# A change to a kernel

A Trainium2 kernel in raw Bass. Each change is traced through the code before it is run; then its result is given, and at the end why.

## The inputs

From the reference program:

~~~python
D_MODEL = 1024
BATCH = 1
SEQ = 1024
DEPTH = 1
HEAD_DIM = 64
RWKV_HEADS = 8
RWKV_WIDTH = RWKV_HEADS * HEAD_DIM
DECAY_LORA = 32
AAA_LORA = 32
ATTN_HEADS = 8
ATTN_WIDTH = ATTN_HEADS * HEAD_DIM
MIX_WIDTH = RWKV_WIDTH + ATTN_WIDTH
Q_RANK = 256
KV_RANK = 128
IDX_HEADS = 4
IDX_DIM = 64
TOPK_MAX = 256
Q_BLOCK = 128
NORM_EPS = 1e-6
LN_EPS = 1e-5
GN_EPS = 64e-5
SHIFT_SIZES = [RWKV_WIDTH, RWKV_WIDTH, RWKV_WIDTH, DECAY_LORA, AAA_LORA]
SHIFT_COLS = sum(SHIFT_SIZES)
IN_SIZES = [SHIFT_COLS, RWKV_WIDTH, Q_RANK, KV_RANK, IDX_DIM, IDX_HEADS, ATTN_WIDTH]
IN_COLS = sum(IN_SIZES)
SHIFT_SPLITS = np.cumsum(SHIFT_SIZES)[:-1].tolist()
IN_SPLITS = np.cumsum(IN_SIZES)[:-1].tolist()
DEPTH_2 = 2
MLA_HEADS = 4
QK_NOPE = 128
QK_ROPE = 64
V_HEAD = 128
Q_RANK_2 = 384
KV_RANK_2 = 256
ROPE_THETA = 10000.0
HG_HEADS = 4
HG_KEY = 128
HG_VAL = 128
HG_CHUNK = 64
MLA_WIDTH = MLA_HEADS * V_HEAD
HG_WIDTH = HG_HEADS * HG_VAL
HG_FDIM = HG_HEADS * HG_KEY
DENSE_FF = 2816
def setup_inputs(seed=0):
    out = dict(first_inputs(seed))
    for name, value in second_inputs(seed + 1).items():
        if name != "x":
            out[name + "_2"] = value
    return out
def setup_inputs(seed=0):
    import zlib
    import numpy as np
    out = dict(_drawn_inputs(seed))
    spreads = {}
    factors = {'k_k': 3.022,
     'kv_norm_g': 3.813,
     'kidx_g': 3.337,
     'kidx_b': 4.185,
     'q_a_norm_2': 4.445,
     'kv_a_norm_2': 3.872,
     'hg_lower_bounds_2': 6.107,
     'hg_out_norm_2': 4.143,
     'ffn_norm_2': 2.842}
    for name, (base, spread) in spreads.items():
        noise = np.random.default_rng([zlib.crc32(name.encode()), seed]).standard_normal(out[name].shape)
        drawn = base * np.exp(spread * noise) if base else spread * noise
        out[name] = __import__('jax').numpy.asarray(drawn.astype(out[name].dtype))
    for name, factor in factors.items():
        out[name] = (out[name] * factor).astype(out[name].dtype)
    return out
~~~

## The kernel

This version passes the check below. Parts that the changes do not touch are left out, as marked.

~~~python
import math
from contextlib import ExitStack
import numpy as np
import concourse.bass as bass
from concourse import mybir
F32 = mybir.dt.float32
F32R = mybir.dt.float32r
I32 = mybir.dt.int32
U32 = mybir.dt.uint32
ALU = mybir.AluOpType
ACT = mybir.ActivationFunctionType
AX = mybir.AxisListType.X
T = 1024
D = 1024
P = 128
NT = T // P
KD = D // P
HALF = 512
NEG = -1.0e30
TAKEN = -3.0e38
CH = 64
NCH = T // CH
LEVELS = 6
TOPK = 256
# ... lines 25 to 31 stand in the diff
_n = 0
for _name, _w in (("norm_g", 8), ("mu", 13), ("w0", 4), ("a0", 4), ("k_k", 4), ("k_a", 4), ("r_k", 4),
                  ("gn_g", 4), ("gn_b", 4), ("q_norm_g", 2), ("kv_norm_g", 1), ("kidx_g", 1), ("kidx_b", 1),
                  ("mix0", 8), ("mix1", 8), ("ffn0", 8), ("ffn1", 8), ("qa0", 3), ("qa1", 3),
                  ("kva0", 2), ("kva1", 2), ("hgn0", 1), ("hgn1", 1), ("lb0", 4), ("lb1", 4), ("inv", 1)):
# ... lines 37 to 47 left out
class Links:
    def __init__(self, eng, sem, base=0):
        self.eng, self.sem, self.base, self.n = eng, sem, base, 0
    def __call__(self, ins):
        self.n += 1
        ins.then_inc(self.sem, 1)
        self.eng.wait_ge(self.sem, self.base + self.n)
class Core:
    def __init__(self, nc, dram, ctx):
        self.nc, self.dram, self.ctx = nc, dram, ctx
        self.ps = ctx.enter_context(nc.psum_tensor("ps", [P, 8, HALF], F32))
# ... lines 59 to 61 left out
    def settle(self, eng):
        eng.sem_inc(self.passed, 1)
    def c(self, name, p0=0, p1=P):
        o, w = CST[name]
        return self.cst[p0:p1, o:o + w]
    def v(self, name, j, p0=0, p1=P):
        o, _ = VEC[name]
# ... lines 69 to 72 left out
class Stage:
    def __init__(self, core, name):
        self.nc, self.name, self.stack, self.sems = core.nc, name, ExitStack(), []
    def sem(self, name):
        s = self.nc.alloc_semaphore(f"{self.name}_{name}")
        self.sems.append(s)
        return s
    def sb(self, name, shape, dt=F32):
        return self.stack.enter_context(self.nc.sbuf_tensor(f"{self.name}_{name}", shape, dt))
    def end(self):
        self.nc.clear_and_free_semaphores(self.sems)
        self.nc.all_engine_barrier()
        self.stack.close()
# ... lines 86 to 90 left out
def pairs(eng, count, body, first=0):
# ... lines 92 to 104 left out
    st = Stage(core, "const")
    loaded = st.sem("loaded")
    with nc.Block("const") as block:
        @block.sync
        def _(sp):
            sp.dma_start(core.cst[:, :], d["constants"]).then_inc(loaded, 16)
            sp.dma_start(core.vec[:, :], d["vectors"]).then_inc(loaded, 16)
            sp.wait_ge(loaded, 32)
    st.end()
def norm_transpose(core, name, x, xT, gain, source=None):
    nc = core.nc
    st = Stage(core, name)
    parts = xT if isinstance(xT, tuple) else None
    whole = st.sb("whole", [P, 2, KD, P]) if parts else None
    made, rounded, rested = st.sem("made"), st.sem("rounded"), st.sem("rested")
# ... lines 120 to 122 left out
    xs = st.sb("scaled", [P, 2, D])
    loaded = [st.sem(f"loaded{i}") for i in range(NT)]
    summed, mean, root, inverse = st.sem("summed"), st.sem("mean"), st.sem("root"), st.sem("inverse")
    scaled, turned, placed = st.sem("scaled"), st.sem("turned"), st.sem("placed")
# ... lines 127 to 130 left out
            def _(sp):
                for b in range(NT):
                    sp.dma_start(x[:, b, :], source[b * P:(b + 1) * P, :]).then_inc(loaded[b], 16)
# ... lines 134 to 189 left out
                    last = nc.tensor.transpose(ps4[:, b % 2, k, :], xs[:, b % 2, k * P:(k + 1) * P], core.c("eye"))
                last.then_inc(turned, 1)
    st.end()
def gemm_t(core, name, weights, count, kb, xT, dest, first=0, func=ACT.Copy):
    nc = core.nc
    st = Stage(core, name)
    w = st.sb("w", [P, 2, kb * P])
    loaded = [st.sem("loaded0"), st.sem("loaded1")]
    product, psum_free = st.sem("product"), st.sem("psum_free")
# ... lines 199 to 223 left out
        def _(act):
            act.sem_inc(psum_free, 2)
            def one(n, u, i):
                act.wait_ge(product, n + 1)
                nc.scalar.activation(dest(n), core.ps[:, 2 * u:2 * u + 2, :].rearrange("p a n -> p (a n)"),
                                     func).then_inc(psum_free, 1)
            pairs(act, count, one)
# ... lines 231 to 233 left out
    st = Stage(core, name)
    raw = st.sb("raw", [P, 2, KD * P])
    high = st.sb("high", [P, 2, KD * P], F32R)
    low = st.sb("low", [P, 2, KD * P], F32R)
    buf = st.sb("buf", [P, 2, T])
    x_high, x_low = xT
    loaded = [st.sem(f"loaded{i}") for i in range(2)]
    stored = [st.sem(f"stored{i}") for i in range(2)]
    rounded, split, product, psum_free = (st.sem(x) for x in ("rounded", "split", "product", "psum_free"))
# ... lines 243 to 309 left out
        def _(dve):
            def split_block(n, u):
                dve.wait_ge(rounded, n + 1)
                nc.vector.tensor_tensor(low[:, u, :], raw[:, u, :], high[:, u, :].bitcast(F32), ALU.subtract).then_inc(split, 1)
            pairs(dve, total, lambda n, u, i: split_block(n, u))
# ... lines 315 to 317 left out
    st = Stage(core, "shift")
# ... lines 319 to 324 left out
        def _(act):
            for n, p in enumerate(blocks):
                if n >= 2:
                    act.wait_ge(step, n - 1)
                nc.scalar.activation(diff[:, n % 2, 0:1], p[:, 0:1], ACT.Copy, scale=-1.0).then_inc(first_token, 1)
        @block.gpsimd
        def _(pool):
            for n, p in enumerate(blocks):
                if n >= 2:
                    pool.wait_ge(step, n - 1)
                nc.gpsimd.tensor_tensor(diff[:, n % 2, 1:T], p[:, 0:T - 1], p[:, 1:T], ALU.subtract).then_inc(subtracted, 1)
        @block.vector
        def _(dve):
            for n, p in enumerate(blocks):
                dve.wait_ge(subtracted, n + 1)
                dve.wait_ge(first_token, n + 1)
                nc.vector.scalar_tensor_tensor(p, diff[:, n % 2, :], core.v("mu", n), p, ALU.mult, ALU.add).then_inc(step, 1)
# ... lines 342 to 344 left out
    st = Stage(core, "operands")
    tmp = st.sb("tmp", [P, 4, T])
    low = st.sb("low", [64, T])
    up = st.sb("up", [64, 2, 512])
    one_ka = st.sb("one_ka", [P, 4])
    wide = lambda x: x.rearrange("p a n -> p (a n)")
    R, K, V, KK, A = big[:, 1], big[:, 3], big[:, 4], big[:, 0], big[:, 2]
    two = lambda j: core.ps[:, 2 * j:2 * j + 2, :].rearrange("p b n -> p (b n)")
    loaded, lowr, lora, gates, heads = (st.sem(x) for x in ("loaded", "lowrank", "lora", "gates", "heads"))
    d_link, scanned, keyed, squared, rooted, bounded, inverse, unit, eased, keys, removed, products, before, e1, e2, e3, u1 = (
        st.sem(x) for x in ("d_link", "scanned", "keyed", "squared", "rooted", "bounded", "inverse", "unit", "eased", "keys",
                            "removed", "products", "before", "exp_up", "exp_before", "exp_down", "used_up"))
    with nc.Block("operands") as block:
        @block.sync
        def _(sp):
            sp.dma_start(up[:, 0, :], d["w_up"]).then_inc(loaded, 16)
            sp.dma_start(up[:, 1, :], d["a_up"]).then_inc(loaded, 16)
            sp.wait_ge(loaded, 32)
# ... lines 363 to 469 left out
    st = Stage(core, "chunks")
# ... lines 471 to 492 left out
    ps = core.ps
# ... lines 494 to 516 left out
                for k, (first, source, sem, count) in enumerate(((1, slice(2, 5), "turned", 3), (0, slice(0, 1), "r_ready", 1))):
# ... lines 518 to 543 left out
                        last = nc.tensor.transpose(ps[:, 4, r * P:(r + 1) * P], in_bd[:, w, 1 + j, r, :], core.c("eye"))
# ... lines 545 to 759 left out
    st = Stage(core, "rwkv_out")
# ... lines 761 to 764 left out
        st.sem(x) for x in ("sums", "centred", "squared", "meanvar", "rooted", "inverse", "normed", "scaled", "added"))
# ... lines 766 to 777 left out
        def _(act):
            for j in range(4):
                act.wait_ge(centred, j + 1)
                nc.scalar.activation(var[:, j, :], dev[:, j, :], ACT.Square).then_inc(squared, 1)
            for j in range(4):
                act.wait_ge(meanvar, j + 1)
                nc.scalar.activation(var[:, j, :], var[:, j, :], ACT.Sqrt).then_inc(rooted, 1)
# ... lines 785 to 811 left out
    st = Stage(core, name)
# ... lines 813 to 815 left out
    mean_ready, centred_done, squared, sums, meansq, rooted, d_link = (
        st.sem(x) for x in ("mean_ready", "centred", "squared", "sums", "meansq", "rooted", "d_link"))
# ... lines 818 to 868 left out
    st = Stage(core, name)
    turned, free = st.sem("turned"), st.sem("free")
# ... lines 871 to 873 left out
        def _(pe):
            for n, g in enumerate(groups):
                if n >= 2:
                    pe.wait_ge(free, n - 1)
                for m, (_, src) in enumerate(g):
                    last = nc.tensor.transpose(core.ps[:, n % 2, m * P:(m + 1) * P], src, core.c("eye"))
                last.then_inc(turned, 1)
        @block.scalar
        def _(act):
            for n, g in enumerate(groups):
                act.wait_ge(turned, n + 1)
                for m, (dst, _) in enumerate(g):
                    last = nc.scalar.activation(dst, core.ps[:, n % 2, m * P:m * P + dst.shape[1]], ACT.Copy)
                last.then_inc(free, 1)
# ... lines 888 to 892 left out
    st = Stage(core, "index")
# ... lines 894 to 896 left out
    logits, rectified, added, d_link = (st.sem(x) for x in ("logits", "rectified", "added", "d_link"))
# ... lines 898 to 915 left out
        def _(act):
            for n, (b, h) in enumerate(units):
                w = (b + 1) * P
                act.wait_ge(logits, n + 1)
                if n >= 2:
                    act.wait_ge(added, n - 1)
                nc.scalar.activation(relu[:, n % 2, 0:w], two(2 * (n % 4), w), ACT.Relu).then_inc(rectified, 1)
# ... lines 923 to 953 left out
    st = Stage(core, name)
# ... lines 955 to 1062 left out
def pair_products(core, name, dst, units, gate=None, scale=1.0, rows=P):
    nc = core.nc
    st = Stage(core, name)
    product, free = st.sem("product"), st.sem("free")
# ... lines 1067 to 1081 left out
            def _(act):
                for n in range(len(units)):
                    act.wait_ge(product, n + 1)
                    nc.scalar.activation(dst(n), ps(n), ACT.Copy, scale=scale).then_inc(free, 1)
        else:
            @block.vector
            def _(dve):
                for n in range(len(units)):
                    dve.wait_ge(product, n + 1)
                    nc.vector.tensor_tensor(dst(n), ps(n), gate(n), ALU.mult).then_inc(free, 1)
# ... lines 1092 to 1094 left out
    st = Stage(core, name)
    loaded = st.sem("loaded")
    with nc.Block(name) as block:
        @block.sync
        def _(sp):
            for dst, src in moves:
                sp.dma_start(dst, src).then_inc(loaded, 16)
            sp.wait_ge(loaded, 16 * len(moves))
    st.end()
def product_rows(core, name, lhsT, kb, weights, n_half, dst, source=None, out=None):
    nc = core.nc
    st = Stage(core, name)
    whole = not isinstance(lhsT, tuple)
    N = n_half * kb
    raw = st.sb("raw", [P, 2, HALF])
    high = st.sb("high", [P, 2, HALF], F32R)
    low = st.sb("low", [P, 2, HALF], F32R)
    x_high = st.sb("x_high", [P, 2, T], F32R) if whole else None
    x_low = st.sb("x_low", [P, 2, T], F32R) if whole else None
    loaded = [st.sem(f"loaded{i}") for i in range(2)]
    xin = [st.sem(f"xin{i}") for i in range(n_half)]
    rounded, split, used, product, added, written = (st.sem(x) for x in ("rounded", "split", "used", "product", "added", "written"))
# ... lines 1117 to 1185 left out
def norm_rows(core, name, x, gain_row, out=None, source=None):
    nc = core.nc
    st = Stage(core, name)
# ... lines 1189 to 1192 left out
    loaded, summed, mean, root, inverse, normed, written = (
        st.sem(n) for n in ("loaded", "summed", "mean", "root", "inverse", "normed", "written"))
# ... lines 1195 to 1231 left out
    st = Stage(core, "rope")
# ... lines 1233 to 1235 left out
    loaded, d_link, reduced, sines = (st.sem(x) for x in ("loaded", "d_link", "reduced", "sines"))
# ... lines 1237 to 1241 left out
        def _(sp):
            sp.dma_start(pos_i[:, :], core.dram["positions"].to_broadcast([P, T])).then_inc(loaded, 16)
# ... lines 1244 to 1261 left out
        def _(act):
            act.wait_ge(reduced, 1)
            nc.scalar.activation(table[:, :], ang[:, :], ACT.Sin).then_inc(sines, 1)
# ... lines 1265 to 1267 left out
    st = Stage(core, name)
    scaled, product, free = st.sem("scaled"), st.sem("product"), st.sem("free")
    with nc.Block(name) as block:
        @block.vector
        def _(dve):
            for n, x in enumerate(blocks):
                nc.vector.tensor_tensor(x, x, table[:, :], ALU.mult).then_inc(scaled, 1)
# ... lines 1275 to 1285 left out
        def _(act):
            for n, x in enumerate(blocks):
                act.wait_ge(product, n + 1)
                nc.scalar.activation(dst[0:64, n, :], core.ps[0:64, 2 * (n % 4):2 * (n % 4) + 2, :].rearrange("p a n -> p (a n)"),
                                     ACT.Copy).then_inc(free, 1)
# ... lines 1291 to 1293 left out
    st = Stage(core, name)
    low = st.sb("low", [P, 8, 4])
    small = st.sb("small", [P, 4, T])
    wide = lambda x: x.rearrange("p a n -> p (a n)")
    shifted, exps, sig, ready, logs, d_link = (st.sem(x) for x in ("shifted", "exps", "sigmoids", "ready", "logs", "d_link"))
# ... lines 1299 to 1342 left out
    st = Stage(core, name)
# ... lines 1344 to 1356 left out
    ps = core.ps
# ... lines 1358 to 1365 left out
        pairs(eng, NCH, step, first=2)
# ... lines 1367 to 1505 left out
    st = Stage(core, name)
# ... lines 1507 to 1511 left out
        def _(act):
            for j in range(4):
                nc.scalar.activation(sq[:, j, :], oT[:, j, :], ACT.Square).then_inc(squared, 1)
            for j in range(4):
                act.wait_ge(meansq, j + 1)
                nc.scalar.activation(sq[:, j, :], sq[:, j, :], ACT.Sqrt).then_inc(rooted, 1)
        @block.tensor
        def _(pe):
            for j in range(4):
                pe.wait_ge(squared, j + 1)
                for h in range(2):
                    last = nc.tensor.matmul(core.ps[:, 2 * j + h, :], core.c("ones"), sq[:, j, h * HALF:(h + 1) * HALF],
                                            start=True, stop=True)
                last.then_inc(sums, 1)
# ... lines 1526 to 1542 left out
def route(core, xT, gates, slots, experts, tiles):
    nc, d = core.nc, core.dram
    st = Stage(core, "route")
# ... lines 1546 to 1548 left out
    which = st.sb("which", [P, NT, 8], U32)
    whichf = st.sb("whichf", [P, NT, 8])
    hot = st.sb("hot", [P, 2, NT, NEXP])
    both = st.sb("both", [P, NT, NEXP])
    g = st.sb("g", [P, 4, NT])
    rank = st.sb("rank", [P, NT, NEXP])
    ex = st.sb("ex", [P, 6, NEXP])
    over = st.sb("over", [P, NPASS + 1, NEXP])
    left = st.sb("left", [P, NPASS + 1, NEXP])
    ef = st.sb("ef", [P, NPASS + 1])
# ... lines 1559 to 1565 stand in the diff
        @block.sync
        def _(sp):
            sp.dma_start(rw[:, :, :], d["router"]).then_inc(loaded, 16)
        @block.tensor
        def _(pe):
            pe.wait_ge(loaded, 16)
            for b in range(NT):
                for k in range(KD):
                    last = nc.tensor.matmul(core.ps[:, 0, b * 8:b * 8 + 8], xT[:, k, b * P:(b + 1) * P], rw[:, k, :],
                                            start=(k == 0), stop=(k == KD - 1))
            last.then_inc(product, 1)
            pe.wait_ge(counted, 1)
# ... lines 1578 to 1583 left out
            last.then_inc(ranked, 1)
        @block.scalar
        def _(act):
            act.wait_ge(diffed, 1)
            nc.scalar.activation(g[:, 1, :], g[:, 0, :], ACT.Exp).then_inc(e_done, 1)
        @block.vector
        def _(dve):
            link = Links(dve, d_link)
            tt, ts = nc.vector.tensor_tensor, nc.vector.tensor_scalar
            dve.wait_ge(product, 1)
# ... lines 1594 to 1598 left out
            for k in range(2):
                link(tt(hot[:, k, :, :], core.c("iota8").unsqueeze(1).to_broadcast([P, NT, NEXP]),
                        whichf[:, :, k:k + 1].to_broadcast([P, NT, NEXP]), ALU.is_equal))
            tt(both[:, :, :], hot[:, 0, :, :], hot[:, 1, :, :], ALU.add).then_inc(counted, 1)
            tt(g[:, 0, :], top[:, :, 1], top[:, :, 0], ALU.subtract).then_inc(diffed, 1)
            dve.wait_ge(e_done, 1)
            link(ts(g[:, 2, :], g[:, 1, :], 1.0, None, ALU.add))
            link(nc.vector.reciprocal(gates[:, 0, :], g[:, 2, :]))
            link(tt(gates[:, 1, :], gates[:, 0, :], g[:, 1, :], ALU.mult))
# ... lines 1608 to 1619 stand in the diff
                link(tt(hot[:, k, :, :], hot[:, k, :, :], rank[:, :, :], ALU.mult))
                link(nc.vector.tensor_reduce(slotf[:, k, :], hot[:, k, :, :], AX, ALU.add))
            link(nc.vector.tensor_copy(slots[:, :, :], slotf[:, :, :]))
            each = [P, NPASS + 1, NEXP]
            by_pass, by_expert = (lambda x: x.unsqueeze(2).to_broadcast(each)), (lambda x: x.unsqueeze(1).to_broadcast(each))
            link(tt(over[:, :, :], by_expert(ex[:, 3, :]), by_pass(core.c("pass")), ALU.is_le))
# ... lines 1626 to 1639 stand in the diff
            nc.vector.tensor_copy(token[:, :], core.c("tok")).then_inc(ready, 1)
        @block.gpsimd
        def _(pool):
            nc.gpsimd.memset(zero[:, :], 0).then_inc(cleared, 1)
            pool.wait_ge(cleared, 1)
            nc.gpsimd.dma_start(d["slot_token"].rearrange("(p n) one -> p (n one)", p=P), zero[:, :]).then_inc(scattered, 16)
            pool.wait_ge(scattered, 16)
            pool.wait_ge(ready, 1)
            for k in range(2):
                for b in range(NT):
                    nc.gpsimd.indirect_dma_start(
                        d["slot_token"], bass.IndirectOffsetOnAxis(ap=slots[:, k, b:b + 1], axis=0),
                        token[:, b:b + 1], None).then_inc(scattered, 16)
            pool.wait_ge(scattered, 16 * (2 * NT + 1))
    st.end()
def swiglu_passes(core, name, NC, weights, out, experts=None, tiles=None, residual=None):
    nc, d = core.nc, core.dram
    st = Stage(core, name)
    NB, AHEAD = 4, 2
# ... lines 1659 to 1661 left out
    raw = st.sb("raw", [P, NB, 3, D])
    high = st.sb("high", [P, NB, 3, D], F32R)
    low = st.sb("low", [P, NB, 3, D], F32R)
    index = st.sb("index", [P, 2], U32)
    xs = st.sb("xs", [P, 2, D])
    xs_parts = st.sb("xs_parts", [P, KD, 2, SLOTS], F32R)
    xs_high, xs_low = xs_parts[:, :, 0, :], xs_parts[:, :, 1, :]
    total = st.sb("total", [P, 2, 2, P])
    silu = st.sb("silu", [P, 2, SLOTS])
    hid = st.sb("hid", [P, 2, SLOTS])
    hid_high = st.sb("hid_high", [P, 2, SLOTS], F32R)
    hid_low = st.sb("hid_low", [P, 2, SLOTS], F32R)
    y = st.sb("y", [P, 2, D])
    loaded = [st.sem(f"loaded{i}") for i in range(NB)]
    (summed, y_loaded, indexed, gathered, turned, x_high, x_low, rounded, split, product, silu_done, hid_made, hid_rounded, hid_split, down,
     y_copied_a, y_copied_v, written) = (
        st.sem(x) for x in ("summed", "y_loaded", "indexed", "gathered", "turned", "x_high", "x_low", "rounded", "split", "product", "silu", "hid_made",
                            "hid_rounded", "hid_split", "down", "y_scalar", "y_vector", "written"))
    ps = core.ps
    SPLIT0 = 3 * NB
    bank = lambda u, m, width: ps[:, u % 2, m * SLOTS:m * SLOTS + width]
    rows_psum = ps[:, 2:4, :].rearrange("p b (k n) -> p (b k) n", k=4)
    def chunks(eng, body, shift):
        G = NC // NB
        for f in range(NB):
            body(f, (f + shift) % NB)
        with eng.Fori(1, G - 1, 1) as g:
            for u in range(NB):
                body(g * NB + u, (u + shift) % NB)
        for f in range((G - 1) * NB, NC):
            body(f, (f + shift) % NB)
    def passes(eng, body, otherwise=None):
# ... lines 1694 to 1707 left out
    with nc.Block(name) as block:
        @block.sync
        def _(sp):
            def fetch(e, f, v):
                row = f if e is None else e * NC + f
                src = weights[row] if isinstance(row, int) else weights[bass.ds(row, 1)].rearrange("a p n -> p (a n)")
                sp.dma_start(raw[:, v, :, :].rearrange("p a n -> p (a n)"), src).then_inc(loaded[v], 16)
            def one_pass(j, shift, e, e_next):
                def one(f, u):
                    sp.wait_ge(split, 3 * (j * NC + f - 1) + SPLIT0)
                    over = isinstance(f, int) and f + AHEAD >= NC
                    fetch(e_next if over else e, f + AHEAD - NC if over else f + AHEAD, (u + AHEAD) % NB)
                chunks(sp, one, shift)
# ... lines 1721 to 1769 left out
            def turn(a):
                for k in range(KD):
                    last = nc.tensor.transpose(rows_psum[:, k, :], xs[:, a, k * P:(k + 1) * P], core.c("eye"))
                last.then_inc(turned, 1)
# ... lines 1774 to 1833 left out
            def place(a, n):
                act.wait_ge(turned, n)
                nc.scalar.activation(xs_high[:, :, a * P:(a + 1) * P], rows_psum, ACT.Copy).then_inc(x_high, 1)
            def write(j):
                act.dma_start(out[bass.ds(j * SLOTS, SLOTS), :].rearrange("(a p) n -> p a n", p=P), y[:, :, :]).then_inc(written, 16)
# ... lines 1839 to 1875 left out
        def _(dve):
# ... lines 1877 to 1884 left out
            def place(a, n):
                dve.wait_ge(x_high, n)
                part = slice(a * P, (a + 1) * P)
                nc.vector.tensor_tensor(xs_low[:, :, part], rows_psum, xs_high[:, :, part].bitcast(F32), ALU.subtract).then_inc(x_low, 1)
# ... lines 1889 to 1896 left out
            def one_pass(j, width, shift):
                def one(f, u):
                    h = slice(0, width)
                    up = bank(u, 1, SLOTS)
                    ahead = (u + AHEAD) % NB, j * NC + f + AHEAD
                    if width == P:
# ... lines 1903 to 1907 left out
                        up = total[:, u % 2, 1, :]
                    split_chunk(*ahead, (0,))
                    dve.wait_ge(silu_done, j * NC + f + 1)
                    nc.vector.tensor_tensor(hid[:, u % 2, h], silu[:, u % 2, h], up, ALU.mult).then_inc(hid_made, 1)
# ... lines 1912 to 1914 left out
                    dve.wait_ge(hid_rounded, j * NC + f + 1)
                    nc.vector.tensor_tensor(hid_low[:, u % 2, h], hid[:, u % 2, h], hid_high[:, u % 2, h].bitcast(F32),
                                            ALU.subtract).then_inc(hid_split, 1)
                    split_chunk(*ahead, (2,))
                if routed and width > P:
                    dve.sem_inc(summed, 2 * NC)
                chunks(dve, one, shift)
                place(1, 2 * (j + 1) + 2)
                dve.wait_ge(down, (j + 1) * NC + 2)
                if routed:
                    dve.wait_ge(written, 16 * (j + 1))
                else:
                    dve.wait_ge(y_loaded, 16 * (j + 1))
                if not routed:
                    for n in range(4):
                        part = y[:, n // 2, (n % 2) * HALF:(n % 2 + 1) * HALF]
                        last = nc.vector.tensor_tensor(part, part, ps[:, 4 + n, :], ALU.add)
                    last.then_inc(y_copied_v, 2)
                elif width > P:
                    for h in range(2):
                        nc.vector.tensor_copy(y[:, 1, h * HALF:(h + 1) * HALF], ps[:, 6 + h, :]).then_inc(y_copied_v, 1)
                else:
# ... lines 1937 to 1942 stand in the diff
    rows = st.sb("rows", [P, 4, D])
    loaded = [st.sem(f"loaded{b}") for b in range(NT)]
    gathered = [st.sem(f"gathered{i}") for i in range(4)]
    added = st.sem("added")
    with nc.Block("combine") as block:
        @block.sync
        def _(sp):
            for b in range(NT):
                sp.dma_start(x[:, b, :], source[b * P:(b + 1) * P, :]).then_inc(loaded[b], 16)
        @block.gpsimd
        def _(pool):
            for n in range(2 * NT):
# ... lines 1955 to 1957 left out
                nc.gpsimd.indirect_dma_start(rows[:, n % 4, :], None, d["y_slot"],
                                             bass.IndirectOffsetOnAxis(ap=slots[:, k, b:b + 1], axis=0)).then_inc(gathered[n % 4], 16)
        @block.vector
        def _(dve):
            for n in range(2 * NT):
# ... lines 1963 to 1967 left out
                dve.wait_ge(gathered[n % 4], 16 * (n // 4 + 1))
# ... lines 1969 to 1971 left out
def build(nc, dram, dump=None, until=None):
    with ExitStack() as ctx:
# ... lines 1974 to 1976 left out
        with nc.sbuf_tensor("rope_table", [P, T], F32) as table:
# ... lines 1978 to 1986 left out
def dense_ffn(core, source, out):
    nc, d = core.nc, core.dram
    with nc.sbuf_tensor("ffn_x", [P, NT, D], F32) as x:
        norm_rows(core, "ffn_norm", x, d["dense_g"], d["h_rows"], source)
    swiglu_passes(core, "dense", DFF // P, d["dense"], out, residual=source)
def expert_ffn(core, source, out):
    nc, d = core.nc, core.dram
    with nc.sbuf_tensor("gates", [P, 2, NT], F32) as gates, nc.sbuf_tensor("slots", [P, 2, NT], U32) as slots, \
            nc.sbuf_tensor("experts_of", [P, NPASS + 1], U32) as experts, nc.sbuf_tensor("tiles", [P, NPASS + 1], U32) as tiles:
        with nc.sbuf_tensor("moe_xT", [P, KD, T], F32) as xT, nc.sbuf_tensor("moe_x", [P, NT, D], F32) as x:
# ... lines 1997 to 2003 stand in the diff
def split_tensors(core, stack, name, shape):
    return tuple(stack.enter_context(core.nc.sbuf_tensor(f"{name}_{part}", shape, F32R)) for part in ("high", "low"))
def mix_layer(core, l, table, source, out, dump):
    nc, d = core.nc, core.dram
    with ExitStack() as s1:
        sb = lambda name, shape: s1.enter_context(nc.sbuf_tensor(f"{name}{l}", shape, F32))
        mixT = sb("mixT", [P, 8, T])
        with ExitStack() as s2:
            sb2 = lambda name, shape: s2.enter_context(nc.sbuf_tensor(f"{name}{l}", shape, F32))
# ... lines 2013 to 2028 left out
        with ExitStack() as s2:
            sb2 = lambda name, shape: s2.enter_context(nc.sbuf_tensor(f"{name}{l}", shape, F32))
            turned = sb2("turned", [64, 5, T])
            down = sb2("down", [P, 6, T])
# ... lines 2033 to 2059 left out
def first_block(core, dump):
    nc, d = core.nc, core.dram
    with nc.sbuf_tensor("index_weight", [P, NT, IDX_HEADS], F32) as weight:
        with nc.sbuf_tensor("big", [P, 5, 4, T], F32) as big, nc.sbuf_tensor("small", [P, T], F32) as small:
# ... lines 2064 to 2073 left out
            with nc.sbuf_tensor("space", [P, 8, T], F32) as space, nc.sbuf_tensor("bonus", [P, 4, T], F32) as bonus,                     nc.sbuf_tensor("decay_end", [P, 4, NCH], F32) as decay_end:
                rwkv_operands(core, big, small, decay_end, bonus, space[:, 0:4], space[:, 4:8])
                rwkv_chunks(core, big, decay_end, space)
                gate = big[:, 0]
# ... lines 2078 to 2080 left out
        with nc.sbuf_tensor("mixT", [P, 8, T], F32) as mixT:
# ... lines 2082 to 2084 left out
            with nc.sbuf_tensor("x_res", [P, NT, D], F32) as x:
# ... lines 2086 to 2130 left out
        def _(pe):
            for b in range(NT):
                last = nc.tensor.transpose(core.ps[:, b // 4, (b % 4) * P:(b % 4 + 1) * P], small[:, b * P:(b + 1) * P], core.c("eye"))
            last.then_inc(turned, 1)
        @block.scalar
        def _(act):
            act.wait_ge(turned, 1)
            for b in range(NT):
                o = (b % 4) * P + 64
                nc.scalar.activation(weight[:, b, :], core.ps[:, b // 4, o:o + IDX_HEADS], ACT.Copy, scale=IDX_HEADS ** -0.5)
# ... lines 2141 to 2179 left out
def laid_out(a):
# ... lines 2181 to 2236 left out
    chunks = lambda gate, up, down: np.concatenate([blocks_of(gate), blocks_of(up), down.reshape(-1, P, D)], 2)
# ... lines 2238 to 2240 left out
def kernel(**inputs):
# ... lines 2242 to 2244 left out
    nc = bacc.Bacc("TRN2", target_bir_lowering=False, num_devices=1)
    dram = {name: nc.dram_tensor(name, a.shape, mybir.dt.from_np(a.dtype), kind="ExternalInput").ap()
            for name, a in arrays.items()}
    for name in ("x_block", "x_mixed0", "x_ffn", "x_mixed1", "h_rows"):
# ... lines 2249 to 2256 stand in the diff
    return result.results[0]["out"].reshape(1, T, D)
~~~

## The check

Each version is built for the chip and then run in the instruction-level simulator with its race detector on. The run must end, and the outputs must be finite and agree with the reference within bounds. A version can fail by a data race, a semaphore race, a deadlock, NaN or inf, wrong values, a read of memory that it has not written, or a refusal by the build. The simulator fills memory that was never written with NaN and refuses most reads of bytes that still belong to an earlier tile.

## Change 1, to the kernel above

~~~diff
--- before.py
+++ after.py
@@ -25,7 +25,10 @@
 IDX_HEADS = 4
 SLOTS = 256
 NEXP = 8
-NPASS = 2 * T // SLOTS + NEXP - 1
+ROOM = 288
+MAIN = 256
+TAIL = ROOM - MAIN
+NPASS = (2 * T - NEXP) // ROOM + NEXP
 EFF = 3584
 DFF = 2816
 VEC = {}
@@ -1559,7 +1562,7 @@
     first = st.sb("first", [P, NPASS + 1])
     slotf = st.sb("slotf", [P, 2, NT])
     token = st.sb("token", [P, NT], U32)
-    zero = st.sb("zero", [P, (NPASS + 1) * SLOTS // P], U32)
+    zero = st.sb("zero", [P, (NPASS + 1) * ROOM // P], U32)
     loaded, product, d_link, e_done, counted, ready, cleared, scattered, ranked, diffed = (
         st.sem(x) for x in ("loaded", "product", "d_link", "exp", "counted", "ready", "cleared", "scattered", "ranked", "diffed"))
     with nc.Block("route") as block:
@@ -1608,12 +1611,12 @@
             dve.wait_ge(ranked, 1)
             link(nc.vector.tensor_copy(ex[:, 0, :], core.ps[:, 2, 0:8]))
             link(ts(ex[:, 1, :], ex[:, 0, :], 0.0, None, ALU.is_gt))
-            for j in range(1, T // SLOTS):
-                link(ts(ex[:, 2, :], ex[:, 0, :], float(j * SLOTS), None, ALU.is_gt))
+            for j in range(1, -(-T // ROOM)):
+                link(ts(ex[:, 2, :], ex[:, 0, :], float(j * ROOM), None, ALU.is_gt))
                 link(tt(ex[:, 1, :], ex[:, 1, :], ex[:, 2, :], ALU.add))
             link(nc.vector.tensor_tensor_scan(ex[:, 3, :], core.c("ones")[:, 0:NEXP], ex[:, 1, :], 0.0, ALU.mult, ALU.add))
             link(tt(ex[:, 4, :], ex[:, 3, :], ex[:, 1, :], ALU.subtract))
-            link(ts(ex[:, 4, :], ex[:, 4, :], float(SLOTS), None, ALU.mult))
+            link(ts(ex[:, 4, :], ex[:, 4, :], float(ROOM), None, ALU.mult))
             link(tt(rank[:, :, :], core.ps[:, 1, 0:64].rearrange("p (b e) -> p b e", b=NT),
                     ex[:, 4, :].unsqueeze(1).to_broadcast([P, NT, NEXP]), ALU.add))
             for k in range(2):
@@ -1626,14 +1629,14 @@
             link(nc.vector.tensor_reduce(ef[:, :], over[:, :, :], AX, ALU.add))
             link(ts(ef[:, :], ef[:, :], float(NEXP - 1), None, ALU.min))
             link(nc.vector.tensor_copy(experts[:, :], ef[:, :]))
-            link(ts(first[:, :], core.c("pass"), float(SLOTS), None, ALU.mult))
+            link(ts(first[:, :], core.c("pass"), float(ROOM), None, ALU.mult))
             link(tt(left[:, :, :], by_expert(ex[:, 4, :]), by_pass(first[:, :]), ALU.is_le))
             link(tt(over[:, :, :], left[:, :, :], over[:, :, :], ALU.subtract))
             link(tt(ex[:, 5, :], ex[:, 4, :], ex[:, 0, :], ALU.add))
             link(tt(left[:, :, :], by_expert(ex[:, 5, :]), by_pass(first[:, :]), ALU.subtract))
             link(tt(left[:, :, :], left[:, :, :], over[:, :, :], ALU.mult))
             link(nc.vector.tensor_reduce(ef[:, :], left[:, :, :], AX, ALU.add))
-            link(ts(first[:, :], ef[:, :], float(P), None, ALU.is_gt))
+            link(ts(first[:, :], ef[:, :], float(MAIN), None, ALU.is_gt))
             link(ts(ef[:, :], ef[:, :], 0.0, None, ALU.is_gt))
             link(tt(ef[:, :], ef[:, :], first[:, :], ALU.add))
             link(nc.vector.tensor_copy(tiles[:, :], ef[:, :]))
@@ -1937,6 +1940,286 @@
                     nc.vector.tensor_copy(y[:, 0, HALF:D], ps[:, 5, :]).then_inc(y_copied_v, 2)
             passes(dve, one_pass)
     st.end()
+def expert_passes(core, name, NC, weights, out, experts, tiles):
+    nc, d = core.nc, core.dram
+    st = Stage(core, name)
+    NB, NR, AHEAD, UNITS = 4, 2, 2, 6
+    KEPT = MAIN + P
+    assert NC % NB == 0
+    raw = st.sb("raw", [P, NR, 3, D])
+    high = st.sb("high", [P, NB, 3, D], F32R)
+    low = st.sb("low", [P, NB, 3, D], F32R)
+    index = st.sb("index", [P, 3], U32)
+    xs = st.sb("xs", [P, 3, D])
+    xs_high = st.sb("xs_high", [P, KD, ROOM], F32R)
+    xs_low = st.sb("xs_low", [P, KD, ROOM], F32R)
+    silu = st.sb("silu", [P, 2, ROOM])
+    hid = st.sb("hid", [P, 2, ROOM])
+    hid_high = st.sb("hid_high", [P, 2, KEPT], F32R)
+    hid_low = st.sb("hid_low", [P, 2, MAIN], F32R)
+    y = st.sb("y", [P, 3, D])
+    y_tail = st.sb("y_tail", [TAIL, D])
+    loaded = [st.sem(f"loaded{i}") for i in range(NR)]
+    (indexed, gathered, turned, x_high, x_low, rounded, split, gate_made, up_made, silu_done, hid_made, hid_rounded, hid_split, down,
+     y_main, y_rest, tail_moved, written, padded_sem) = (
+        st.sem(x) for x in ("indexed", "gathered", "turned", "x_high", "x_low", "rounded", "split", "gate", "up", "silu", "hid_made",
+                            "hid_rounded", "hid_split", "down", "y_main", "y_rest", "tail_moved", "written", "padded"))
+    ps = core.ps
+    SPLIT0 = 3 * NB
+    unit = lambda h: ps[:, h, :].rearrange("p (k n) -> p k n", k=4)
+    tile_cols = lambda a: (a * P, P if a < 2 else TAIL)
+    def chunks(eng, body):
+        G = NC // NB
+        for f in range(NB):
+            body(f, f % NB)
+        with eng.Fori(1, G - 1, 1) as g:
+            for u in range(NB):
+                body(g * NB + u, u)
+        for f in range((G - 1) * NB, NC):
+            body(f, f % NB)
+    def passes(eng, body, otherwise=None):
+        with eng.Fori(0, NPASS, 1) as j:
+            n = eng.value_load(tiles[0:1, bass.ds(j, 1)], min_val=0, max_val=2)
+            with eng.If(n > 1):
+                body(j, ROOM)
+            with eng.If(n == 1):
+                body(j, MAIN)
+            if otherwise is not None:
+                with eng.If(n == 0):
+                    otherwise(j)
+    with nc.Block(name) as block:
+        @block.sync
+        def _(sp):
+            def fetch(e, f, v):
+                row = e * NC + f
+                src = weights[bass.ds(row, 1)].rearrange("a p n -> p (a n)")
+                sp.dma_start(raw[:, v, :, :].rearrange("p a n -> p (a n)"), src).then_inc(loaded[v], 16)
+            first = sp.value_load(experts[0:1, 0:1], min_val=0, max_val=NEXP - 1)
+            for f in range(AHEAD):
+                fetch(first, f, f)
+            with sp.Fori(0, NPASS, 1) as j:
+                n = sp.value_load(tiles[0:1, bass.ds(j, 1)], min_val=0, max_val=2)
+                with sp.If(n > 0):
+                    e = sp.value_load(experts[0:1, bass.ds(j, 1)], min_val=0, max_val=NEXP - 1)
+                    e_next = sp.value_load(experts[0:1, bass.ds(j + 1, 1)], min_val=0, max_val=NEXP - 1)
+                    def one(f, u):
+                        sp.wait_ge(split, 3 * (j * NC + f + 1) + SPLIT0)
+                        over = isinstance(f, int) and f + AHEAD >= NC
+                        fetch(e_next if over else e, f + AHEAD - NC if over else f + AHEAD, u % NR)
+                    chunks(sp, one)
+        @block.gpsimd
+        def _(pool):
+            def gather(j):
+                for a in range(3):
+                    first, count = tile_cols(a)
+                    src = d["slot_token"][j * ROOM + first:j * ROOM + first + count, :] if isinstance(j, int) \
+                        else d["slot_token"][bass.ds(j * ROOM + first, count), :]
+                    nc.gpsimd.dma_start(index[0:count, a:a + 1], src).then_inc(indexed, 16)
+                pool.wait_ge(indexed, 48 * (j + 1))
+                core.settle(pool)
+                for a in range(3):
+                    count = tile_cols(a)[1]
+                    nc.gpsimd.indirect_dma_start(xs[0:count, a, :], None, d["h_rows"],
+                                                 bass.IndirectOffsetOnAxis(ap=index[0:count, a:a + 1], axis=0)).then_inc(gathered, 16)
+                pool.wait_ge(gathered, 48 * (j + 1))
+            nc.gpsimd.memset(xs[:, 2, :], 0.0).then_inc(padded_sem, 1)
+            pool.wait_ge(padded_sem, 1)
+            gather(0)
+            with pool.Fori(0, NPASS, 1) as j:
+                n = pool.value_load(tiles[0:1, bass.ds(j, 1)], min_val=0, max_val=2)
+                with pool.If(n > 0):
+                    pool.wait_ge(turned, UNITS * (j + 1))
+                    gather(j + 1)
+        @block.tensor
+        def _(pe):
+            pe.sem_inc(down, 2)
+            def turn(a, h):
+                for k in range(4):
+                    c = (4 * h + k) * P
+                    last = nc.tensor.transpose(unit(h)[:, k, :], xs[:, a, c:c + P], core.c("eye"))
+                last.then_inc(turned, 1)
+            pe.wait_ge(gathered, 48)
+            for a in range(3):
+                for h in range(2):
+                    if a:
+                        pe.wait_ge(x_low, 2 * (a - 1) + h + 1)
+                    turn(a, h)
+            def one_pass(j, width):
+                pe.wait_ge(x_low, UNITS * (j + 1))
+                core.settle(pe)
+                def down_tile(v, a, first, last_one):
+                    for h in range(2):
+                        c = slice(h * HALF, (h + 1) * HALF)
+                        if a < 2:
+                            rows = slice(a * P, (a + 1) * P)
+                            terms = ((hid_high[:, v % 2, rows], high), (hid_high[:, v % 2, rows], low), (hid_low[:, v % 2, rows], high))
+                        else:
+                            both = hid_high[:, v % 2, MAIN:KEPT]
+                            terms = ((both, high), (both, low))
+                        for i, (x, w) in enumerate(terms):
+                            last = nc.tensor.matmul(ps[:, 2 + 2 * a + h, :], x, w[:, v, 2, c],
+                                                    start=first and i == 0, stop=last_one and i == len(terms) - 1)
+                    return last
+                def product(m, u):
+                    for k in range(KD):
+                        c = slice(k * P, (k + 1) * P)
+                        for i, (w, x) in enumerate(((high, xs_high), (high, xs_low), (low, xs_high))):
+                            last = nc.tensor.matmul(ps[:, m, 0:width], w[:, u, m, c], x[:, k, 0:width],
+                                                    start=(k == 0 and i == 0), stop=(k == KD - 1 and i == 2))
+                    return last
+                n_tiles = 3 if width > MAIN else 2
+                def one(f, u):
+                    n = j * NC + f
+                    pe.wait_ge(split, 3 * n + SPLIT0 + 1)
+                    pe.wait_ge(silu_done, n + 1)
+                    core.settle(pe)
+                    product(0, u).then_inc(gate_made, 1)
+                    pe.wait_ge(split, 3 * n + SPLIT0 + 2)
+                    pe.wait_ge(hid_made, n + 1)
+                    core.settle(pe)
+                    product(1, u).then_inc(up_made, 1)
+                    if isinstance(f, int) and f == 0:
+                        return
+                    if isinstance(f, int) and f == 1:
+                        pe.wait_ge(y_main, j + 1)
+                        pe.wait_ge(y_rest, j + 1)
+                    pe.wait_ge(hid_split, n)
+                    pe.wait_ge(split, 3 * n + SPLIT0)
+                    core.settle(pe)
+                    v = (u - 1) % NB
+                    if not (isinstance(f, int) and f == NC - 1):
+                        for a in range(n_tiles):
+                            last = down_tile(v, a, isinstance(f, int) and f == 1, False)
+                        last.then_inc(down, 1)
+                        return
+                    for a in range(3):
+                        if a < n_tiles:
+                            last = down_tile(v, a, False, False)
+                            if a == n_tiles - 1:
+                                last.then_inc(down, 1)
+                        for h in range(2):
+                            if a:
+                                pe.wait_ge(x_low, UNITS * (j + 1) + 2 * (a - 1) + h + 1)
+                            elif h == 0:
+                                pe.wait_ge(gathered, 48 * (j + 2))
+                                pe.wait_ge(hid_made, n + 2)
+                            core.settle(pe)
+                            turn(a, h)
+                    pe.wait_ge(hid_split, n + 1)
+                    pe.wait_ge(split, 3 * (n + 1) + SPLIT0)
+                    core.settle(pe)
+                    for a in range(n_tiles):
+                        last = down_tile(u, a, False, True)
+                    last.then_inc(down, 1)
+                chunks(pe, one)
+            passes(pe, one_pass)
+        @block.scalar
+        def _(act):
+            act.sem_inc(silu_done, 1)
+            def round_part(n_loads, v, t):
+                if t == 0:
+                    act.wait_ge(loaded[v % NR], n_loads)
+                nc.scalar.activation(high[:, v, t, :], raw[:, v % NR, t, :], ACT.Copy).then_inc(rounded, 1)
+            def place(a, h, n):
+                first, count = tile_cols(a)
+                act.wait_ge(turned, n)
+                nc.scalar.activation(xs_high[:, 4 * h:4 * h + 4, first:first + count], unit(h)[:, :, 0:count], ACT.Copy).then_inc(x_high, 1)
+            def write(j):
+                act.dma_start(out[bass.ds(j * ROOM, MAIN), :].rearrange("(a p) n -> p a n", p=P), y[:, 0:2, :]).then_inc(written, 16)
+                act.dma_start(out[bass.ds(j * ROOM + MAIN, TAIL), :], y[0:TAIL, 2, :]).then_inc(written, 16)
+            for t in range(3):
+                round_part(16, 0, t)
+            for a in range(3):
+                for h in range(2):
+                    place(a, h, 2 * a + h + 1)
+            for t in range(3):
+                round_part(16, 1, t)
+            def one_pass(j, width):
+                def one(f, u):
+                    n = j * NC + f
+                    v = (u + AHEAD) % NB
+                    loads = (n + AHEAD - u % NR) * (16 // NR) + 16
+                    act.wait_ge(gate_made, n + 1)
+                    nc.scalar.activation(silu[:, u % 2, 0:width], ps[:, 0, 0:width], ACT.Silu).then_inc(silu_done, 1)
+                    act.wait_ge(down, n + 1)
+                    round_part(loads, v, 0)
+                    round_part(loads, v, 1)
+                    act.wait_ge(hid_made, n + 2)
+                    nc.scalar.activation(hid_high[:, u % 2, 0:width], hid[:, u % 2, 0:width], ACT.Copy).then_inc(hid_rounded, 1)
+                    if isinstance(f, int) and f == NC - 1:
+                        for a in range(3):
+                            for h in range(2):
+                                place(a, h, UNITS * (j + 1) + 2 * a + h + 1)
+                    round_part(loads, v, 2)
+                chunks(act, one)
+                act.wait_ge(down, (j + 1) * NC + 2)
+                act.wait_ge(written, 32 * (j + 1))
+                if width > MAIN:
+                    nc.scalar.activation(y_tail[:, :], ps[TAIL:2 * TAIL, 6:8, :].rearrange("p a n -> p (a n)"), ACT.Copy).then_inc(tail_moved, 1)
+                else:
+                    act.sem_inc(tail_moved, 1)
+                nc.scalar.activation(y[:, 0, :], ps[:, 2:4, :].rearrange("p a n -> p (a n)"), ACT.Copy).then_inc(y_main, 1)
+                act.wait_ge(y_main, j + 2)
+                act.wait_ge(y_rest, j + 2)
+                write(j)
+            act.sem_inc(y_main, 1)
+            passes(act, one_pass, lambda j: act.sem_inc(written, 32))
+            act.wait_ge(written, 32 * (NPASS + 1))
+        @block.vector
+        def _(dve):
+            nc.vector.memset(y[:, 2, :], 0.0).then_inc(y_rest, 1)
+            nc.vector.memset(hid_high[:, :, MAIN + 2 * TAIL:KEPT].bitcast(F32), 0.0).then_inc(hid_made, 1)
+            dve.wait_ge(y_rest, 1)
+            dve.wait_ge(hid_made, 1)
+            dve.sem_inc(written, 32)
+            dve.sem_inc(split, SPLIT0)
+            def place(a, h, n):
+                first, count = tile_cols(a)
+                dve.wait_ge(x_high, n)
+                part = (slice(None), slice(4 * h, 4 * h + 4), slice(first, first + count))
+                nc.vector.tensor_tensor(xs_low[part], unit(h)[:, :, 0:count], xs_high[part].bitcast(F32), ALU.subtract).then_inc(x_low, 1)
+            def split_part(v, n, t):
+                dve.wait_ge(rounded, 3 * n + t + 1)
+                nc.vector.tensor_tensor(low[:, v, t, :], raw[:, v % NR, t, :], high[:, v, t, :].bitcast(F32), ALU.subtract).then_inc(split, 1)
+            for t in range(3):
+                split_part(0, 0, t)
+            for a in range(3):
+                for h in range(2):
+                    place(a, h, 2 * a + h + 1)
+            for t in range(3):
+                split_part(1, 1, t)
+            def one_pass(j, width):
+                def one(f, u):
+                    n = j * NC + f
+                    h = slice(0, width)
+                    v = (u + AHEAD) % NB
+                    split_part(v, n + AHEAD, 0)
+                    split_part(v, n + AHEAD, 1)
+                    dve.wait_ge(silu_done, n + 2)
+                    dve.wait_ge(up_made, n + 1)
+                    nc.vector.tensor_tensor(hid[:, u % 2, h], silu[:, u % 2, h], ps[:, 1, h], ALU.mult).then_inc(hid_made, 1)
+                    dve.wait_ge(hid_rounded, n + 1)
+                    last = nc.vector.tensor_tensor(hid_low[:, u % 2, :], hid[:, u % 2, 0:MAIN], hid_high[:, u % 2, 0:MAIN].bitcast(F32), ALU.subtract)
+                    if width > MAIN:
+                        last = nc.vector.tensor_tensor(hid_high[:, u % 2, ROOM:ROOM + TAIL], hid[:, u % 2, MAIN:ROOM],
+                                                       hid_high[:, u % 2, MAIN:ROOM].bitcast(F32), ALU.subtract)
+                    last.then_inc(hid_split, 1)
+                    if isinstance(f, int) and f == NC - 1:
+                        for a in range(3):
+                            for b in range(2):
+                                place(a, b, UNITS * (j + 1) + 2 * a + b + 1)
+                    split_part(v, n + AHEAD, 2)
+                chunks(dve, one)
+                dve.wait_ge(down, (j + 1) * NC + 2)
+                dve.wait_ge(written, 32 * (j + 1))
+                nc.vector.tensor_copy(y[:, 1, :], ps[:, 4:6, :].rearrange("p a n -> p (a n)"))
+                dve.wait_ge(tail_moved, j + 1)
+                if width > MAIN:
+                    nc.vector.tensor_tensor(y[0:TAIL, 2, :], y_tail[:, :], ps[0:TAIL, 6:8, :].rearrange("p a n -> p (a n)"), ALU.add).then_inc(y_rest, 1)
+                else:
+                    dve.sem_inc(y_rest, 1)
+            passes(dve, one_pass)
+    st.end()
 def combine(core, x, source, gates, slots):
     nc, d = core.nc, core.dram
     st = Stage(core, "combine")
@@ -1997,7 +2280,7 @@
             norm_transpose(core, "moe_norm", x, xT, "ffn1", source)
             norm_rows(core, "moe_rows", x, d["ffn_g"], d["h_rows"])
             route(core, xT, gates, slots, experts, tiles)
-        swiglu_passes(core, "experts", EFF // P, d["experts"], d["y_slot"], experts, tiles)
+        expert_passes(core, "experts", EFF // P, d["experts"], d["y_slot"], experts, tiles)
         with nc.sbuf_tensor("moe_y", [P, NT, D], F32) as x:
             combine(core, x, source, gates, slots)
             norm_rows(core, "final_norm", x, d["final_norm"], out)
@@ -2249,8 +2532,8 @@
         dram[name] = nc.dram_tensor(name, (T, D), F32).ap()
     for name, blocks in (("spill_down", 6), ("spill_gate", 4), ("spill_gate2", 4), ("spill_rwkv", 4)):
         dram[name] = nc.dram_tensor(name, (P, blocks, T), F32).ap()
-    dram["y_slot"] = nc.dram_tensor("y_slot", (NPASS * SLOTS, D), F32).ap()
-    dram["slot_token"] = nc.dram_tensor("slot_token", ((NPASS + 1) * SLOTS, 1), U32).ap()
+    dram["y_slot"] = nc.dram_tensor("y_slot", (NPASS * ROOM, D), F32).ap()
+    dram["slot_token"] = nc.dram_tensor("slot_token", ((NPASS + 1) * ROOM, 1), U32).ap()
     dram["out"] = nc.dram_tensor("out", (T, D), F32, kind="ExternalOutput").ap()
     build(nc, dram)
     result = run_bass_kernel_spmd(nc, [arrays], core_ids=[0])
~~~

### Trace

1. The hunks, in order.
 - Constants: ROOM 288, MAIN 256, TAIL 32, and a new NPASS.
 - `zero` is sized by ROOM.
 - `route`: expert pass thresholds, slot bases and `first` use ROOM; the `tiles` threshold is MAIN.
 - New `expert_passes`: SBUF raw, high, low, index, xs, xs_high, xs_low, silu, hid, hid_high, hid_low, y, y_tail. PSUM bank 0 is gate and transposes, bank 1 is up and transposes, banks 2-7 are down. There are 21 semaphores.
 - The call site, and the sizes of `y_slot` and `slot_token`.

2. Counts. NPASS = 2040 // 288 + 8 = 15, equal to the old 8 + 7, so the width of `core.c("pass")` is unchanged. The sum of ceilings is at most (2048 + 8*287)/288, so 15 suffices. Thresholds 288, 576 and 864 give up to 4 passes for 1024 tokens. `slot_token` has 16*288 = 4608 = 128*36 rows, matching `zero`. The gather for pass 15 stays inside.

3. Space. raw 24576, high and low 98304, xs 12288, xs_high and xs_low 18432, silu and hid 4608, hid_high 3072, hid_low 2048, y 12288, y_tail 4096: about 179.7 KB, against about 190 KB for the old stage. It is smaller.

4. Is each load count right? Slot `u % 2` holds chunk n+2, and `loads` = (n+2-u%2)*8+16: n=0 gives 32, n=1 gives 32, n=27 gives 240. The second load of slot 0 is chunk 2, so 32 is exact. SP fetches it after `split` reaches 3*(n+1)+12, when all three parts of chunk n have left raw. One load per slot is in flight.

5. Are high and low overwritten early? The scalar engine waits `down` at n+1. `down` starts at 2, f=0 adds none, each later f adds one and the last adds another, so a pass adds NC = 28. At f=2 the wait is 3, met by chunk 0's down product. Slot (u+2)%4 held chunk n-2, whose gate and up products came earlier in matmul order. The same wait protects `hid_high[:, u % 2]`.

6. The gate and up banks. `product(0)` waits `silu_done` n+1, seeded 1, so the previous silu has read bank 0. `product(1)` waits `hid_made` n+1, seeded by the memset, so bank 1 has been read. At f=27 the first turn waits `hid_made` n+2, covering both banks. Each later turn waits `x_low` 6(j+1)+2(a-1)+h+1, exactly the vector read of the same bank.

7. Does the end of a pass deadlock? PE does down tile 0 and turns (0,0) and (0,1). Scalar has done the first two roundings and `hid_high`, and enters place. Vector has done `hid_split` and follows `x_high`. Turns 3 to 6 follow `x_low`. Only then does the third rounding run, releasing the wait on split 3(n+1)+12. `gathered` 48(j+2) needs only the previous pass's turns, so the cycle is open.

8. Unwritten bytes. `xs[:, 2, :]` is zeroed before gather(0), and later gathers write rows 0-31 only. In `hid_high`, 256:288 come from scalar, 288:320 from vector, 320:384 from the memset. Row 2 of y is zeroed, so a narrow pass can send its tail. Banks 6 and 7 are read only when width is 288. The two `both` terms put the high part in rows 0-31 and the low part in 32-63; y_tail adds them. Values are right.

9. `written`. The vector seed is 32 and each pass adds 32, either by two writes or, if empty, by scalar. Empty passes come last. The vector wait of pass j precedes its `y_rest`, which scalar needs before going on, so a later scalar increment cannot meet that wait.

10. Evacuation, wide pass. Vector copies `y[:, 1, :]` from banks 4 and 5 with no increment, then `tensor_tensor(y[0:TAIL, 2, :], ...)` carries `.then_inc(y_rest, 1)`. The vector queue is strict FIFO, so the last instruction's completion stands for the copy as well.

11. Evacuation, narrow pass. The lines are `nc.vector.tensor_copy(y[:, 1, :], ...)` with no `then_inc`, `dve.wait_ge(tail_moved, j + 1)`, then `dve.sem_inc(y_rest, 1)`. Does the increment mean that the copy is complete? `tail_moved` in this branch comes from `act.sem_inc(tail_moved, 1)`, which knows nothing of the vector copy. The Trainium skill's PSUM page says that a sequencer-only increment waits for earlier instructions to be dispatched, not completed, and that a completion signal is to sit on the producing instruction or on a drain. So `y_rest` can reach j+2 while the copy is writing.

12. Who relies on it? Scalar waits `y_main` j+2, its own copy, and `y_rest` j+2, then `write(j)` starts a DMA that reads `y[:, 0:2, :]`. Nothing else orders the vector write of `y[:, 1, :]` before that read. By the VectorE cost row the copy takes about (120+1024)/0.96 = 1190 ns, and the scalar copy about (172+1024)/1.2 = 1000 ns. DMA start-up may hide the fault in the values, but it is not an ordering.

13. Banks 4 and 5 under the next pass: PE at f=1 also waits `hid_split` from later vector work, in FIFO order behind the copy. That use is ordered; the DMA read is not.

14. Is a narrow pass run? The 2048 assignments average 256 per expert, so the least loaded has at most 256; if it has any, its pass holds 1 to 256 rows, `tiles` is 1 and the narrow body runs. Otherwise a remainder pass very likely does.

15. Other operands. The tail read at PSUM partition 32 starts on a quadrant, the final add has one PSUM input, and N = 288 fits a bank. The memset through `bitcast(F32)` writes zeros; whether the builder accepts it cannot be settled from the printed lines.

16. Weighing. The schedule, counts and values close. The open place is the narrow branch's detached `y_rest` increment, leaving the vector copy into `y[:, 1, :]` unordered with the output DMA. The likely report is a data race there, unless the simulator takes a queue increment as following the completion of earlier vector work.

Verdict before the run: it fails with a data race (chance of passing: 36 in 100).

### Result

The version failed with a data race.

~~~text
RaceCondition: Single-core race (core 0)
READ(experts_y) without proper synchronization with prior op WRITE(experts_y) which is DVE instruction #3763, but this READ is only synchronized with DVE instructions through #3759. The current op is SDMA packets on HWDGE queue of Activation (qActDynamicHW) engines 0,1,2,3,4,5,6,7,8,9,10,11,12,13,14,15 (#34 on engine 0).
Prior Instruction I-23244 : DVE TensorCopy wait:S[experts_written]>=R[DVE_tmp_23241] out=[dt.float32@experts_y_set+1024:[[3072, 128], [1, 1024]]] in=[dt.float32@ps_set+2048:[[4096, 128], [1, 1024]]] 
Current Instruction I-22505 : ACT DMACopy out=[dt.float32@y_slot_set:R[Activation_tmp_22503][[1024, 128], [131072, 2], [1, 1024]], R64[Activation_bcreg1_lo:Activation_bcreg1_hi]] in=[dt.float32@experts_y_set:[[3072, 128], [1024, 2], [1, 1024]], R64[Activation_bcreg1_lo:Activation_bcreg1_hi]] queue=qActDynamicHW mode=Copy oob_is_err=True cce_op=AluOpType.bypass single_packet=False ant_dge_precooked=True  update:S[experts_written]+=16
~~~

## Trying a fix

Steps 11 and 12 found this fault. I-23244, DVE #3763, is the vector `tensor_copy` into `y[:, 1, :]`; I-22505 is the `write(j)` DMA, synchronized only through #3759. In the narrow branch `y_rest` must be raised by that copy, since `dve.sem_inc(y_rest, 1)` proves no completion.

~~~diff
--- before.py
+++ after.py
@@ -2213,10 +2213,10 @@
                 dve.wait_ge(down, (j + 1) * NC + 2)
                 dve.wait_ge(written, 32 * (j + 1))
-                nc.vector.tensor_copy(y[:, 1, :], ps[:, 4:6, :].rearrange("p a n -> p (a n)"))
                 dve.wait_ge(tail_moved, j + 1)
+                main_copy = nc.vector.tensor_copy(y[:, 1, :], ps[:, 4:6, :].rearrange("p a n -> p (a n)"))
                 if width > MAIN:
                     nc.vector.tensor_tensor(y[0:TAIL, 2, :], y_tail[:, :], ps[0:TAIL, 6:8, :].rearrange("p a n -> p (a n)"), ALU.add).then_inc(y_rest, 1)
                 else:
-                    dve.sem_inc(y_rest, 1)
+                    main_copy.then_inc(y_rest, 1)
             passes(dve, one_pass)
     st.end()
~~~

In the narrow branch the copy itself now raises `y_rest`, so the scalar wait for j + 2 follows its write, and the DMA follows that. The wide branch still raises it once, on the add behind the copy in the same queue. Counts and space stay the same. The scalar engine raises `tail_moved` before it waits for `y_rest`, so moving the wait ahead of the copy closes no cycle. What remains is a later fault or a value bound that the race hid. Chance of passing: 86 in 100.

The patched version passed the check.

The run confirms that the check finds no race once the narrow copy raises `y_rest`; the patched version was not run on a chip. The patch cures the fault. It gives up an overlap: the copy now starts after `tail_moved`, so behind the tail move in a wide pass, an order not needed. "must be raised by that copy" is too strong: a counted wait on the copy before the `sem_inc` would also serve. No other place in the printed lines of `expert_passes` shows the slip.

## Why change 1 failed

The deciding rule is on the Trainium skill's page "PSUM — Partial Sum Buffer": an increment made by the sequencer alone waits for earlier instructions to be dispatched, not completed, so on its own it is not a completion signal; the page puts that on the producing instruction or on a drain. Before the change, the narrow branch's printed copy in `swiglu_passes` carried `.then_inc(y_copied_v, 2)` itself.

A chip is exposed too: the DMA may send stale rows 128 to 255 of a pass. Not run.

The trace in hindsight. Step 11 decided it, and step 12 named the consumer; the message confirms both.

Step 7 is false where the third rounding runs, "releasing the wait on split 3(n+1)+12". At j = 0, n = 27 that wait is 96. `split` is 12 + 6 = 18 after chunks 0 and 1 and gains 3 per iteration, so iteration 25 brings it to 18 + 26*3 = 96. The third rounding at n = 27 serves chunk 29. The absence of a cycle still stands.

In step 6, "Each later turn waits `x_low`" holds only from a = 1. The turn (0, 1) at f = 27 has no wait of its own; it follows the first turn's wait for `hid_made` n+2, which covers its bank.

The build doubt in step 15 is settled: the program was built and ran to the race. Step 10's wide ordering, with the increment on the add behind the copy, stays in the patched version, which passed. Whether the failing version's values would have gone wrong is not run.

To carry over. When a branch drops the last compute instruction that carried a semaphore increment, check that its replacement is attached to the remaining producer or to a later compute instruction of its engine, or comes after a counted wait on that producer or an explicit drain: a bare `sem_inc` after an uncounted instruction does not tell a reader on another queue, such as a DMA, that the instruction has completed.
